# A change to a kernel

A Trainium2 kernel in raw Bass. Each change is traced through the code before it is run; then its result is given, and at the end why.

## The inputs

From the reference program:

~~~python
D_MODEL = 2048
BATCH = 1
SEQ = 256
DEPTH = 1
HEAD_DIM = 128
N_HEADS = D_MODEL // HEAD_DIM
H_A = N_HEADS // 2
H_B = N_HEADS - H_A
D_A = H_A * HEAD_DIM
D_B = H_B * HEAD_DIM
D_PROJ = 3 * D_A + 3 * D_B + H_B
DILATED_PATTERNS = ((128, 1), (512, 4), (2048, 16))
NUM_BUCKETS = 32
MAX_DISTANCE = 2048
FOX_BLOCK = 128
D_FF = ((8 * D_MODEL // 3 + 127) // 128) * 128
RMS_EPS = 1e-6
NEG_INF = -1e30
ATTN_SCALE = HEAD_DIM ** -0.5
kernel_name = "hybrid_dilated_fox_macaron"
_drawn_inputs = setup_inputs
def setup_inputs(seed: int = 0) -> dict:
    key = jax.random.key(seed)
    ks = jax.random.split(key, 17)
    f32 = jnp.float32
    def gain(k, shape):
        return (1.0 + 0.02 * jax.random.normal(k, shape)).astype(f32)
    x = jax.random.normal(ks[0], (BATCH, SEQ, D_MODEL), f32)
    ffn1_norm = gain(ks[1], (DEPTH, D_MODEL))
    ffn1_w_in = jax.random.normal(ks[2], (DEPTH, D_MODEL, 2 * D_FF), f32) * D_MODEL ** -0.5
    ffn1_w_out = jax.random.normal(ks[3], (DEPTH, D_FF, D_MODEL), f32) * D_FF ** -0.5
    mix_norm = gain(ks[4], (DEPTH, D_MODEL))
    w_in = jax.random.normal(ks[5], (DEPTH, D_MODEL, D_PROJ), f32) * D_MODEL ** -0.5
    q_norm_a = gain(ks[6], (DEPTH, HEAD_DIM))
    k_norm_a = gain(ks[7], (DEPTH, HEAD_DIM))
    q_norm_b = gain(ks[8], (DEPTH, HEAD_DIM))
    k_norm_b = gain(ks[9], (DEPTH, HEAD_DIM))
    forget_bias = (jnp.linspace(1.0, 4.0, H_B, dtype=f32)[None, :]
                   + 0.1 * jax.random.normal(ks[10], (DEPTH, H_B), f32))
    rel_bias_table = 0.5 * jax.random.normal(ks[11], (NUM_BUCKETS, H_A), f32)
    w_out = jax.random.normal(ks[12], (DEPTH, D_A + D_B, D_MODEL), f32) * (D_A + D_B) ** -0.5
    ffn2_norm = gain(ks[13], (DEPTH, D_MODEL))
    ffn2_w_in = jax.random.normal(ks[14], (DEPTH, D_MODEL, 2 * D_FF), f32) * D_MODEL ** -0.5
    ffn2_w_out = jax.random.normal(ks[15], (DEPTH, D_FF, D_MODEL), f32) * D_FF ** -0.5
    return {"x": x, "ffn1_norm": ffn1_norm, "ffn1_w_in": ffn1_w_in, "ffn1_w_out": ffn1_w_out,
            "mix_norm": mix_norm, "w_in": w_in, "q_norm_a": q_norm_a, "k_norm_a": k_norm_a,
            "q_norm_b": q_norm_b, "k_norm_b": k_norm_b, "forget_bias": forget_bias,
            "rel_bias_table": rel_bias_table, "w_out": w_out, "ffn2_norm": ffn2_norm,
            "ffn2_w_in": ffn2_w_in, "ffn2_w_out": ffn2_w_out}
def setup_inputs(seed=0):
    import zlib
    import numpy as np
    out = dict(_drawn_inputs(seed))
    spreads = {}
    factors = {'ffn1_norm': 6.069,
     'mix_norm': 6.224,
     'q_norm_a': 8.0,
     'k_norm_a': 8.0,
     'q_norm_b': 8.0,
     'k_norm_b': 8.0,
     'ffn2_norm': 7.337}
    for name, (base, spread) in spreads.items():
        noise = np.random.default_rng([zlib.crc32(name.encode()), seed]).standard_normal(out[name].shape)
        drawn = base * np.exp(spread * noise) if base else spread * noise
        out[name] = __import__('jax').numpy.asarray(drawn.astype(out[name].dtype))
    for name, factor in factors.items():
        out[name] = (out[name] * factor).astype(out[name].dtype)
    return out
~~~

## The kernel

This version passes the check below. Parts that the changes do not touch are left out, as marked.

~~~python
import math
from contextlib import ExitStack
import numpy as np
import concourse.bass as bass
from concourse import mybir
P = 128
D_MODEL, SEQ, HEAD_DIM = 2048, 256, 128
D_FF = ((8 * D_MODEL // 3 + 127) // 128) * 128
KT = D_MODEL // P
FT = D_FF // P
TB = SEQ // P
H_A = H_B = 8
N_HEADS = H_A + H_B
D_A = H_A * HEAD_DIM
EPS = 1e-6
SCALE = HEAD_DIM ** -0.5
MASKED = -1e30
NUM_BUCKETS, MAX_DISTANCE = 32, 2048
PATTERNS = ((128, 1), (512, 4), (2048, 16))
VEC = 384
W = 512
UNITS = -(-D_FF // W)
UNIT_W = [min(W, D_FF - W * j) for j in range(UNITS)]
IN_HALVES = KT // 2
N_OUT = D_MODEL // W
PASSES = 2
GROUPS = N_HEADS // 4
N_QKV = 3 * GROUPS
RAW_SLOTS, QKV_RAW_SLOTS, SLOTS, ACT_SLOTS = 6, 3, 4, 4
ACT_PAIRS = -(-FT // 2)
# ... lines 31 to 40 stand in the diff
        items += [("plain", next(plain)) for _ in range(LEADS[c][g])]
        for forms in (("T1", "B11"), ("T3", "T2"), ("B21", "B22"), ("T4",)):
            items += [("form", g, f) for f in forms]
            if forms != ("T4",):
                items.append(("plain", next(plain)))
    return items + [("plain", k) for k in plain]
OUT_ITEMS = [out_items(c) for c in range(PASSES)]
OUT_LEN = len(OUT_ITEMS[0])
# ... lines 49 to 54 stand in the diff
        if g or c:
            items = OUT_ITEMS[c][:OUT_ITEMS[c].index(("form", g - 1, "T4"))] if g else []
            done = sum(1 for it in items if it[0] == "plain")
            at.setdefault(-(-done // 2) + 1 if g else 1, []).append(g)
        else:
            at.setdefault(1, []).append(g)
    loads = []
    for i in range(ACT_PLAIN):
        loads.append(2 * OUT_GROUPS + i)
        for g in at.get(i, []):
            loads += [2 * g, 2 * g + 1]
    return loads
OUT_LOADS = [out_loads(c) for c in range(PASSES)]
IN, OUT = [0, 0], [0, 0]
IN_LEN = 2 * IN_HALVES + UNIT_HALVES * (UNITS - 1)
OUT[0] = IN[0] + IN_LEN
QKV = OUT[0] + PASSES * OUT_LEN
WO = QKV + N_QKV * IN_HALVES
IN[1] = WO + N_OUT * IN_HALVES
OUT[1] = IN[1] + IN_LEN
END = OUT[1] + PASSES * OUT_LEN
IN_P, OUT_P = [0, 0], [0, 0]
OUT_P[0] = 8 * UNITS
QKV_P = OUT_P[0] + PASSES * ACT_PAIRS
# ... lines 79 to 81 left out
END_P = OUT_P[1] + PASSES * ACT_PAIRS
def unit_half(u, j):
    return IN[u] + (2 * IN_HALVES + UNIT_HALVES * (j - 1) if j else 0)
def out_half(u, c, item):
    return OUT[u] + OUT_LEN * c + OUT_ITEMS[c].index(item)
def out_piece(u, c, q):
    return OUT_P[u] + ACT_PAIRS * c + OUT_LOADS[c].index(q)
def raw_slot(n):
    for u, end in ((0, QKV_P), (1, END_P)):
        if OUT_P[u] <= n < end:
            c, i = (n - OUT_P[u]) // ACT_PAIRS, (n - OUT_P[u]) % ACT_PAIRS
            q = OUT_LOADS[c][i] - 2 * OUT_GROUPS
# ... lines 94 to 105 left out
def layer(nc, io, out):
# ... lines 107 to 109 left out
    with ctx:
# ... lines 111 to 142 left out
        act = sb("act", [P, FT, SEQ])
# ... lines 144 to 154 left out
        aw_hi = sb("aw_hi", [P, ACT_SLOTS, 2, SEQ], f32r)
        aw_lo = sb("aw_lo", [P, ACT_SLOTS, 2, SEQ], f32r)
# ... lines 157 to 188 left out
        out_banks = [bank[4:6], bank[6:8], bank[0:2], bank[2:4]]
        vec_dram = nc.dram_tensor("bias_vector", (1, H_A * VEC), f32).ap()
        scratch = nc.dram_tensor("bias_vectors", (P, H_A * VEC), f32).ap()
        def unit_banks(j):
            return (bank[6], bank[7], bank[2], bank[3]) if j % 2 else (bank[0], bank[1], bank[2], bank[3])
        def x_turn_banks(s, n):
            if s == 0:
                return bank[4:6] if n % 2 == 0 else bank[6:8]
            if s == 1:
                return out_banks[n]
            return bank[4:6] if n == 3 else bank[0:2]
        def act_turn_banks(j):
            return bank[2:4] if j == UNITS - 1 else bank[4:6]
        def sem(name):
            return ctx.enter_context(nc.semaphore(name))
        raw_full = [sem(f"raw_full{s}") for s in range(RAW_SLOTS)]
        def piece_half(n, i, n_el):
            return raw[:, raw_slot(n), i * n_el:(i + 1) * n_el]
        def s_sum(f):
# ... lines 208 to 216 stand in the diff
            return raw[:, raw_slot(n), :].rearrange("p (k a f) -> p k a f", k=2, a=2)[:, :, col, :]
        def pair(tile):
            return tile.rearrange("p (k f) -> p k f", k=2)
        gs = [gset[:, 1 - c].rearrange("p b (f k t) -> p (b f) k t", f=2, k=2) for c in range(PASSES)]
        p_banks = [bank[0:4], bank[4:8]]
        weights_hi, weights_lo, weights_used = sem("weights_hi"), sem("weights_lo"), sem("weights_used")
        x_loaded = [sem(f"x_loaded{c}") for c in range(N_OUT)]
        gains_loaded, gains2_loaded, f_loaded, vec_loaded, mixer_loaded, vec_stored, vec_copied = (
            sem(n) for n in ("gains_loaded", "gains2_loaded", "f_loaded", "vec_loaded", "mixer_loaded", "vec_stored", "vec_copied"))
        small_set, ident_zero, ident_ready, table_warm = (sem(n) for n in ("small_set", "ident_zero", "ident_ready", "table_warm"))
        gains_psum, gains_ready, gqk_ready, vec_psum, vec_ready, wf_hi_ready, wf_ready, fT_ready = (
            sem(n) for n in ("gains_psum", "gains_ready", "gqk_ready", "vec_psum", "vec_ready", "wf_hi_ready", "wf_ready", "fT_ready"))
        x_updated, x_psum, x_hi, x_ready = (sem(n) for n in ("x_updated", "x_psum", "x_hi", "x_ready"))
        ss_done, xss_ready, xms_ready, rstd_ready = (sem(n) for n in ("ss_done", "xss_ready", "xms_ready", "rstd_ready"))
        silu_done, act_f_done, act_psum, act_copied, aw_hi_ready, aw_ready = (
            sem(n) for n in ("silu_done", "act_f_done", "act_psum", "act_copied", "aw_hi_ready", "aw_ready"))
        ga_hi, ga_ready, gs_summed, gs_hi, gs_ready, out_sums, p1_copied, p_joined = (
            sem(n) for n in ("ga_hi", "ga_ready", "gs_summed", "gs_hi", "gs_ready", "out_sums", "p1_copied", "p_joined"))
        xg_ready, s_summed, s_hi, s_ready = (sem(n) for n in ("xg_ready", "s_summed", "s_hi", "s_ready"))
# ... lines 236 to 249 left out
        def _(sp):
            def free(n):
                for u in range(2):
# ... lines 253 to 261 left out
                    if OUT_P[u] <= n < end:
                        c = (n - OUT_P[u]) // ACT_PAIRS
                        q = OUT_LOADS[c][(n - OUT_P[u]) % ACT_PAIRS]
                        item = ("form", q // 2, "T4") if q < 2 * OUT_GROUPS else ("plain", min(2 * q + 1, FT - 1))
                        return weights_lo, out_half(u, c, item) + 1
# ... lines 267 to 275 left out
            for u in range(2):
# ... lines 277 to 305 left out
                for c in range(PASSES):
                    for q in OUT_LOADS[c]:
                        t, tiles = 2 * q, min(2, FT - 2 * q)
# ... lines 309 to 328 left out
        def _(pool):
# ... lines 330 to 351 left out
            pool.wait_ge(weights_lo, out_half(0, PASSES - 1, ("form", OUT_GROUPS - 1, "T4")) + 1)
# ... lines 353 to 358 left out
            pool.wait_ge(weights_used, out_half(0, PASSES - 1, ("form", OUT_GROUPS - 1, "T4")) + 1)
# ... lines 360 to 370 left out
        def _(pe):
            mm = nc.tensor.matmul
            def half(h, banks, ks, w, stationary, k_total):
# ... lines 374 to 383 left out
                last.then_inc(weights_used, 1)
# ... lines 385 to 387 left out
            def x_turn(s, n):
                if s:
                    pe.wait_ge(x_updated, 8 * (s - 1) + 2 * (n + 1))
                else:
                    pe.wait_ge(x_loaded[n], 16)
                before = 16 * s + 4 * (n if s else n - 1)
                if before > 0:
                    pe.wait_ge(x_ready, before)
                banks = x_turn_banks(s, n)
                for i in range(4):
                    for b in range(TB):
                        last = nc.tensor.transpose(banks[i // 2][:, (i % 2) * SEQ + b * P:(i % 2) * SEQ + (b + 1) * P],
                                                   x[:, b, (4 * n + i) * P:(4 * n + i + 1) * P], ident[:])
                last.then_inc(x_psum, 1)
            def act_turn(u, j):
                pe.wait_ge(act_f_done, 2 * (UNITS * u + j + 1))
                if UNITS * u + j:
                    pe.wait_ge(act_copied, ACT_PAIRS * u + 2 * j)
# ... lines 406 to 417 left out
            def form(h, bank_out, stationary, w, start):
                for i in range(2):
# ... lines 420 to 427 left out
                    last.then_inc(weights_used, 1)
            def plain(h, k, banks, starts, w, last_k):
# ... lines 430 to 438 left out
                last.then_inc(weights_used, 1)
            def plain_unit(u):
                Y, V, Z, X = unit_banks(0)
                base, w, s = IN[u], UNIT_W[0], 2 * u
                for hh in range(IN_HALVES):
                    pe.wait_ge(x_ready, 16 * s + 2 * hh + 2)
                    plain(base + hh, 2 * hh, (Z, X), (True, True), w, KT - 1)
                    if u == 0 and hh < 3:
                        x_turn(0, hh + 1)
                    if u == 0 and hh == 7:
                        small_products()
                    if u == 1 and hh == 2:
                        x_turn(2, 3)
                for hh in range(IN_HALVES):
                    plain(base + IN_HALVES + hh, 2 * hh, (V, Y), (True, True), w, KT - 1)
            def unit(u, j):
# ... lines 455 to 468 left out
                for i in range(2):
                    plain(base + G0 + i, 2 * i, (Z, X), (False, True), w, -1)
# ... lines 471 to 475 left out
                for i in range(2):
                    plain(base + G1 + i, 4 + 2 * i, (Z, X), (False, False), w, 7)
# ... lines 478 to 480 left out
                for i in range(4):
                    plain(base + U0 + i, 2 * i, (V, Y), (False, False), w, 7)
            def ffn_out(u):
                for c in range(PASSES):
                    (C11, C21), (C12, C22) = out_banks[2 * c], out_banks[2 * c + 1]
                    P5, P1, P7, P6 = p_banks[c]
                    if c:
                        pe.wait_ge(p_joined, 8 * PASSES * u + 4)
                    else:
                        pe.wait_ge(act_copied, ACT_PAIRS * u + 2 * (UNITS - 1))
                    ends = OUT_LEN - 3 if u == 1 and c == 1 else OUT_LEN
                    for i, item in enumerate(OUT_ITEMS[c][:ends]):
                        h = OUT[u] + OUT_LEN * c + i
                        slot = h % SLOTS
                        if item[0] == "plain":
                            k = item[1]
                            a, a_in = act_slot(c, k)
                            pe.wait_ge(aw_ready, act_count(u, c, k))
                            pe.wait_ge(weights_lo, h + 1)
                            for b in range(TB):
                                tok = slice(b * P, (b + 1) * P)
                                st_hi, st_lo = aw_hi[:, a, a_in, tok], aw_lo[:, a, a_in, tok]
                                for n, bank_out in enumerate(((C11, C12), (C21, C22))[b]):
# ... lines 504 to 506 left out
                                    last = mm(bank_out[:], st_lo, hi, start=False, stop=k == FT - 1, skip_group_check=True)
                            last.then_inc(weights_used, 1)
                        else:
                            g, f = item[1], item[2]
                            if f == "T1":
                                pe.wait_ge(gs_ready, group(u, c, g) + 1)
                                if g == 0 and c == 0:
                                    pe.wait_ge(act_copied, ACT_PAIRS * u + 2 * UNITS)
                            if g == 0 and c and f in ("T1", "B11", "T3", "T2"):
                                pe.wait_ge(x_updated, 8 * 2 * u + 1 + ("T1", "B11", "T3", "T2").index(f))
                            if f == "B11":
                                pe.wait_ge(ga_ready, 2 * group(u, c, g) + 2)
                            pe.wait_ge(weights_lo, h + 1)
                            bank_out = {"T1": P5, "B11": P1, "T3": P7, "T2": P6, "B21": C11, "B22": C12, "T4": C21}[f]
                            blk0, blk1 = slice(0, P), slice(P, 2 * P)
                            for k in range(2):
                                if f in ("B11", "B21", "T4"):
                                    a, tok = (2 if f == "B11" else 3), (blk1 if f == "T4" else blk0)
                                    st_hi, st_lo = aw_hi[:, a, k, tok], aw_lo[:, a, k, tok]
                                else:
                                    form_s = ("T1", "T2", "T3", "B22").index(f)
                                    st_hi, st_lo = sfo[:, form_s, k, 0, :], sfo[:, form_s, k, 1, :]
                                hi, lo = whi[:, slot, k * W:(k + 1) * W], wlo[:, slot, k * W:(k + 1) * W]
                                own = f in ("T1", "B11", "T3", "T2")
                                mm(bank_out[:], st_hi, hi, start=own and g == 0 and k == 0, stop=False, skip_group_check=True)
                                mm(bank_out[:], st_hi, lo, start=False, stop=False, skip_group_check=True)
                                last = mm(bank_out[:], st_lo, hi, start=False, stop=own and g == OUT_GROUPS - 1 and k == 1,
                                          skip_group_check=True)
                            last.then_inc(weights_used, 1)
                        if c == 0 and i == 2:
                            act_turn(u, UNITS - 1)
                        if c and u == 0 and i in (OUT_LEN - 4, OUT_LEN - 2):
                            pe.wait_ge(p_joined, 8 + 4)
                            x_turn(1, (i - OUT_LEN + 4) // 2)
                if u:
                    pe.wait_ge(aw_ready, act_count(1, 1, FT - 1))
                for b in range(TB if u else 0):
                    tok = slice(b * P, (b + 1) * P)
                    for n in range(2):
                        for k in range(FT - 3, FT):
                            h = out_half(1, 1, ("plain", k))
                            slot, (a, a_in) = h % SLOTS, act_slot(1, k)
                            pe.wait_ge(weights_lo, h + 1)
                            st_hi, st_lo = aw_hi[:, a, a_in, tok], aw_lo[:, a, a_in, tok]
                            hi, lo = whi[:, slot, n * W:(n + 1) * W], wlo[:, slot, n * W:(n + 1) * W]
                            mm(out_banks[2 + n][b][:], st_hi, hi, start=False, stop=False, skip_group_check=True)
                            mm(out_banks[2 + n][b][:], st_hi, lo, start=False, stop=False, skip_group_check=True)
                            last = mm(out_banks[2 + n][b][:], st_lo, hi, start=False, stop=k == FT - 1, skip_group_check=True)
                        last.then_inc(bank_done, 1)
            def qk_turn(m, r):
                pe.wait_ge(qn_ready, 2 * (m + 1))
                if m or r:
                    pe.wait_ge(qkT_ready, 2 * m + r)
                for i in range(2):
                    for b in range(TB):
                        last = nc.tensor.transpose(turn_bank[:, i * SEQ + b * P:i * SEQ + (b + 1) * P],
# ... lines 563 to 622 left out
            def between(t):
                if t in (1, 2):
                    x_turn(1, 1 + t)
# ... lines 626 to 654 left out
            def out_projection():
                for p, (n, i) in enumerate(WO_ORDER):
# ... lines 657 to 661 left out
                    for c in range(3):
                        if p == WO_DONE[c] + 3:
                            x_turn(2, c)
# ... lines 665 to 669 left out
            x_turn(0, 0)
# ... lines 671 to 682 left out
        def _(act_e):
            A = nc.scalar.activation
            def loaded(n):
                act_e.wait_ge(raw_full[raw_slot(n)], RAW_FULL[n])
            def split(h, src, n_el):
                if h >= SLOTS:
                    act_e.wait_ge(weights_used, h - SLOTS + 1)
                A(whi[:, h % SLOTS, 0:n_el], src, ACT.Copy).then_inc(weights_hi, 1)
# ... lines 691 to 694 left out
            def x_split_hi(s, n, part=range(4)):
                act_e.wait_ge(x_psum, 4 * s + n + 1)
                banks = x_turn_banks(s, n)
                for i in part:
                    k = 4 * n + i
                    A(xs[:, k, 0, :], banks[i // 2][:, (i % 2) * SEQ:(i % 2 + 1) * SEQ], ACT.Copy,
                      scale=gains[:, 16 * s + k:16 * s + k + 1]).then_inc(x_hi, 1)
            def x_squares(s, n):
# ... lines 703 to 706 left out
                for b in range(TB):
                    if s or n:
                        act_e.wait_ge(ss_done, 8 * s + 2 * n + b - 1)
                    A(junk[:, b, :], x[:, b, n * W:(n + 1) * W], ACT.Square, accum_out=ss4[:, s, b, n:n + 1]).then_inc(ss_done, 1)
            def silu(u, j):
                Y, V, Z, X = unit_banks(j)
                w, s = UNIT_W[j], j % 2
                act_e.wait_ge(rstd_ready, 2 * u + 1)
                if j == 0:
                    act_e.wait_ge(weights_used, IN[u] + IN_HALVES)
                else:
                    act_e.wait_ge(gate_added, 2 * ((UNITS - 1) * u + j))
                for b in range(TB):
                    src = (Z, X)[b][:, 0:w] if j == 0 else gset[:, s, b, 0:w]
                    A(gset[:, s, b, 0:w], src, ACT.Silu, scale=rstd[:, 2 * u, b:b + 1]).then_inc(silu_done, 1)
            def act_copy(u, j):
                act_e.wait_ge(act_psum, UNITS * u + j + 1)
                if u == 0 and j == 5:
                    act_e.wait_ge(vec_stored, 16)
                tiles, banks = UNIT_W[j] // P, act_turn_banks(j)
                for i in range(0, tiles, 2):
                    n = min(2, tiles - i)
# ... lines 729 to 743 stand in the diff
                    c0, g0 = (c, g - 1) if g else (c - 1, OUT_GROUPS - 1)
                    act_e.wait_ge(weights_used, out_half(u, c0, ("form", g0, "T4")) + 1)
                else:
                    act_e.wait_ge(weights_used, unit_half(u, UNITS - 1) + B22 + 2)
                act_e.wait_ge(act_copied, ACT_PAIRS * u + 2 * g + 2)
                for i in range(2):
                    A(aw_hi[:, 2 + i, :, :], act[:, 4 * g + 2 * i:4 * g + 2 * i + 2, :], ACT.Copy).then_inc(ga_hi, 1)
            def group_form_hi(u, c, g):
                G = group(u, c, g)
                if g or c:
                    c0, g0 = (c, g - 1) if g else (c - 1, OUT_GROUPS - 1)
                    act_e.wait_ge(weights_used, out_half(u, c0, ("form", g0, "B22")) + 1)
                else:
                    act_e.wait_ge(weights_lo, OUT[u])
                act_e.wait_ge(gs_summed, 4 * G + 4)
                A(sfo[:, :, :, 0, :], gs[c], ACT.Copy).then_inc(gs_hi, 1)
            def copy_p1(u, c):
                act_e.wait_ge(weights_used, out_half(u, c, ("form", OUT_GROUPS - 1, "T2")) + 1)
                act_e.wait_ge(p_joined, 8 * (PASSES * u + c))
                A(p1s[:], p_banks[c][1][:], ACT.Copy).then_inc(p1_copied, 1)
# ... lines 764 to 770 left out
            def plain_unit(u):
                w2 = 2 * UNIT_W[0]
                for i in range(2 * IN_HALVES):
# ... lines 774 to 791 left out
                    if i == 13:
                        for f in range(4):
                            act_e.wait_ge(s_summed, 4 * u + (1, 3, 3, 4)[f])
                            A(sf[:, f, :, 0, :], s_sum(f), ACT.Copy).then_inc(s_hi, 1)
                    if i == 14:
                        silu(u, 0)
            def unit(u, j):
# ... lines 799 to 809 left out
                act_e.wait_ge(weights_used, base + T1 + 2)
                A(gset[:, s, 1, 0:w], Z[:, 0:w], ACT.Copy).then_inc(copied, 1)
                split(base + G0 + 1, piece_half(n + LOAD["G0"], 1, w2), w2)
                act_e.wait_ge(weights_used, base + B11 + 2)
                act_e.wait_ge(act_f_done, 2 * (UNITS * u + j))
                A(p1s[:, 0:w], Y[:, 0:w], ACT.Copy).then_inc(copied, 1)
# ... lines 816 to 822 left out
                act_e.wait_ge(weights_used, base + T2 + 2)
                A(gset[:, s, 0, 0:w], Y[:, 0:w], ACT.Copy).then_inc(copied, 1)
# ... lines 825 to 833 left out
                for i in range(2):
                    split(base + T4 + i, tsum[:, i * w2:(i + 1) * w2], w2)
                loaded(n + LOAD["U0"])
                for i in range(2):
                    split(base + U0 + i, piece_half(n + LOAD["U0"], i, w2), w2)
                loaded(n + LOAD["U1"])
                split(base + U0 + 2, piece_half(n + LOAD["U1"], 0, w2), w2)
                silu(u, j)
                split(base + U0 + 3, piece_half(n + LOAD["U1"], 1, w2), w2)
            def ffn_out(u):
                for c in range(PASSES):
                    for i, item in enumerate(OUT_ITEMS[c]):
                        h = OUT[u] + OUT_LEN * c + i
                        ahead = OUT_ITEMS[c][i:] + (OUT_ITEMS[c + 1] if c + 1 < PASSES else [])
                        if c == 0 and i == 6:
                            act_copy(u, UNITS - 1)
                        if len(ahead) > 3 and ahead[3][0] == "form" and ahead[3][2] == "T1":
                            group_form_hi(u, c if i + 3 < OUT_LEN else c + 1, ahead[3][1])
                        if len(ahead) > 1 and ahead[1][0] == "form" and ahead[1][2] == "T1":
# ... lines 853 to 859 stand in the diff
                        else:
                            g, f = item[1], item[2]
                            G, n0, n1 = group(u, c, g), out_piece(u, c, 2 * g), out_piece(u, c, 2 * g + 1)
                            if f in ("T1", "T3", "T2", "T4"):
                                act_e.wait_ge(out_sums, 4 * G + 1 + ("T1", "T3", "T2", "T4").index(f))
                            src = {"T1": pair(tsum[:, 0:2 * W]), "B11": quarter(n0, 0), "T3": quarter(n0, 1), "T2": quarter(n0, 0),
                                   "B21": quarter(n1, 0), "B22": quarter(n1, 1), "T4": pair(tsum[:, 2 * W:4 * W])}[f]
                            if h >= SLOTS:
                                act_e.wait_ge(weights_used, h - SLOTS + 1)
                            A(pair(whi[:, h % SLOTS, :]), src, ACT.Copy).then_inc(weights_hi, 1)
                        if i == OUT_ITEMS[c].index(("form", OUT_GROUPS - 1, "T4")) - 1:
                            copy_p1(u, c)
                        if c and i in (6, 9):
                            if u == 0:
                                x_squares(1, i // 3 - 2)
                            else:
                                store(i // 3 - 2)
            def head_squares(m):
                c = 3 * (m // 2) + m % 2
                act_e.wait_ge(weights_used, QKV + IN_HALVES * (c + 1))
# ... lines 880 to 883 left out
                for b in range(TB):
                    A(sq[:, b, :], acc[c % 2][b][:], ACT.Square, scale=rstd[:, 1, b:b + 1]).then_inc(sq_done, 1)
            def copy_qkT(m, r):
# ... lines 887 to 891 left out
                if m % 2:
                    A(kT[:, 2 * r:2 * r + 2, :], src, ACT.Copy, scale=gqk[:, g // 2:g // 2 + 1]).then_inc(qkT_ready, 1)
                else:
                    A(qT[:, 2 * r:2 * r + 2, :], src, ACT.Copy).then_inc(qkT_ready, 1)
            def copy_v(g):
                c = 3 * g + 2
                act_e.wait_ge(weights_used, QKV + IN_HALVES * (c + 1))
                if g:
                    act_e.wait_ge(o_psum, 4 * g)
                for b in range(TB):
                    A(vN[:, b, :], acc[c % 2][b][:], ACT.Copy, scale=rstd[:, 1, b:b + 1]).then_inc(v_ready, 1)
            def exps(head):
                act_e.wait_ge(nmax_ready, head + 1)
                q = head % 2
                for b in range(TB):
                    c = slice(b * P, b * P + (b + 1) * P)
                    last = A(prob[:, q, c], prob[:, q, c], ACT.Exp, bias=nmx[:, q, b:b + 1],
                             **({"accum_out": den[:, q, b:b + 1]} if head >= H_A else {}))
                last.then_inc(exp_ready, 1)
            def copy_probT(head):
                act_e.wait_ge(probT_psum, head + 1)
                A(probT[:, head % 2, :], probT_bank[:, 0:3 * P], ACT.Copy).then_inc(probT_ready, 1)
            def mix_split_hi(head):
                act_e.wait_ge(o_psum, head + 1)
                A(mix[:, head, 0, :], o_bank[:, 0:SEQ], ACT.Copy).then_inc(mix_hi, 1)
            def mixer(t):
# ... lines 918 to 921 left out
                if t == 7:
                    x_squares(1, 2)
                    act_e.wait_ge(f_loaded, 32)
                    A(wfs[:, :, 0, :], wf[:], ACT.Copy).then_inc(wf_hi_ready, 1)
                if t == 8:
                    x_squares(1, 3)
                if t == 11:
                    act_e.wait_ge(f_psum, 1)
                    A(fT[:], o_bank[0:2 * H_B, 0:SEQ], ACT.Copy).then_inc(fT_ready, 1)
# ... lines 931 to 941 left out
                if t == 13:
                    act_e.wait_ge(f_psum, 2)
                    A(f_low[:], o_bank[:, 0:2 * TB * H_B].rearrange("p (b a h) -> p b a h", b=TB, a=2)[:, :, 1, :],
                      ACT.Copy).then_inc(f_copied, 1)
                if t == 14:
                    act_e.wait_ge(f_m_ready, 2)
                    A(f_e[:], f_m[:], ACT.Exp).then_inc(f_exped, 1)
                    act_e.wait_ge(f_exped, 1)
                    A(f_e[:], f_e[:], ACT.Ln, bias=1.0).then_inc(f_logged, 1)
# ... lines 951 to 960 left out
            A(junk[:, 0, 0:1], warm[:], ACT.Square).then_inc(table_warm, 1)
# ... lines 962 to 985 left out
        def _(dve):
            V = nc.vector
            def split(h, src, n_el):
                dve.wait_ge(weights_hi, h + 1)
                V.tensor_tensor(wlo[:, h % SLOTS, 0:n_el], src, whi[:, h % SLOTS, 0:n_el].bitcast(f32),
                                ALU.subtract).then_inc(weights_lo, 1)
            def mixer_split(t):
                split(QKV + t, piece_half(QKV_P + t // 2, t % 2, 2 * W), 2 * W)
            def x_split_lo(s, n, part=range(4)):
                banks = x_turn_banks(s, n)
                for i in part:
                    k = 4 * n + i
                    dve.wait_ge(x_hi, 16 * s + 4 * n + 2 * (i // 2) + 2)
                    V.scalar_tensor_tensor(xs[:, k, 1, :], banks[i // 2][:, (i % 2) * SEQ:(i % 2 + 1) * SEQ],
                                           gains[:, 16 * s + k:16 * s + k + 1], xs[:, k, 0, :].bitcast(f32),
                                           ALU.mult, ALU.subtract).then_inc(x_ready, 1)
# ... lines 1002 to 1005 left out
            def form_sums(u):
# ... lines 1007 to 1010 left out
                V.tensor_tensor(A21, A11, A21, ALU.subtract).then_inc(s_summed, 1)
                V.tensor_tensor(A11, A22, A11, ALU.subtract).then_inc(s_summed, 1)
                dve.wait_ge(s_summed, 4 * u + 3)
                V.tensor_tensor(A12, A12, A11, ALU.subtract).then_inc(s_summed, 1)
            def form_splits(u):
                for f in range(4):
                    dve.wait_ge(s_hi, 4 * u + f + 1)
                    V.tensor_tensor(sf[:, f, :, 1, :], s_sum(f), sf[:, f, :, 0, :].bitcast(f32), ALU.subtract).then_inc(s_ready, 1)
# ... lines 1019 to 1022 left out
                V.tensor_scalar(xms[:, s, :], xss[:, s, :], 1.0 / D_MODEL, EPS, ALU.mult, ALU.add).then_inc(xms_ready, 1)
            def x_update(done, banks, n, factor):
                dve.wait_ge(weights_used, done)
                if factor == 0.5:
                    dve.wait_ge(p_joined, 8 * (PASSES * (done in (OUT[1] + OUT_LEN, END)) + n // 2 + 1))
                for b in range(TB):
                    V.scalar_tensor_tensor(x[:, b, n * W:(n + 1) * W], banks[b][:], factor, x[:, b, n * W:(n + 1) * W],
                                           ALU.mult, ALU.add).then_inc(x_updated, 1)
            def swiglu(u, j):
                Y, V_, Z, X = unit_banks(j)
                U, w, s = UNITS * u + j, UNIT_W[j], j % 2
                dve.wait_ge(weights_used, unit_half(u, j + 1) if j + 1 < UNITS else OUT[u])
                dve.wait_ge(rstd_ready, 2 * u + 1)
                dve.wait_ge(silu_done, 2 * U + 2)
                V.scalar_tensor_tensor(gset[:, s, 1, 0:w], Y[:, 0:w], rstd[:, 2 * u, 1:2], gset[:, s, 1, 0:w],
                                       ALU.mult, ALU.mult).then_inc(act_f_done, 1)
                if j:
                    V.tensor_tensor(p1s[:, 0:w], V_[:, 0:w], p1s[:, 0:w], ALU.add).then_inc(c11_done, 1)
                    dve.wait_ge(c11_done, (UNITS - 1) * u + j)
                up0 = p1s if j else V_
# ... lines 1043 to 1051 stand in the diff
                    V.tensor_tensor(aw_lo[:, 2 + i, :, :], act[:, 4 * g + 2 * i:4 * g + 2 * i + 2, :], aw_hi[:, 2 + i, :, :].bitcast(f32),
                                    ALU.subtract).then_inc(ga_ready, 1)
            def group_form_sums(u, c, g):
                G, t, S = group(u, c, g), 4 * g, gs[c]
                A11, A21, A12, A22 = act[:, t:t + 2, 0:P], act[:, t:t + 2, P:2 * P], act[:, t + 2:t + 4, 0:P], act[:, t + 2:t + 4, P:2 * P]
                dve.wait_ge(act_copied, ACT_PAIRS * u + 2 * g + 2)
                dve.wait_ge(act_psum, UNITS * (u + 1) - 1 + c)
                if G:
                    dve.wait_ge(gs_ready, G)
                if G and g == 0:
                    dve.wait_ge(p_joined, 8 * PASSES * u)
                V.tensor_tensor(S[:, 0], A21, A22, ALU.add).then_inc(gs_summed, 1)
                V.tensor_tensor(S[:, 2], A11, A21, ALU.subtract).then_inc(gs_summed, 1)
                dve.wait_ge(gs_summed, 4 * G + 1)
                V.tensor_tensor(S[:, 1], S[:, 0], A11, ALU.subtract).then_inc(gs_summed, 1)
                dve.wait_ge(gs_summed, 4 * G + 3)
                V.tensor_tensor(S[:, 3], A12, S[:, 1], ALU.subtract).then_inc(gs_summed, 1)
            def group_form_lo(u, c, g):
                dve.wait_ge(gs_hi, group(u, c, g) + 1)
                V.tensor_tensor(sfo[:, :, :, 1, :], gs[c], sfo[:, :, :, 0, :].bitcast(f32), ALU.subtract).then_inc(gs_ready, 1)
            def out_sum(u, c, g, f):
                G, n0, n1 = group(u, c, g), out_piece(u, c, 2 * g), out_piece(u, c, 2 * g + 1)
                B11, B12, B21, B22 = quarter(n0, 0), quarter(n0, 1), quarter(n1, 0), quarter(n1, 1)
                if f == "T1":
                    full(n0)
                    full(n1)
                    V.tensor_tensor(pair(tsum[:, 0:2 * W]), B12, B11, ALU.subtract).then_inc(out_sums, 1)
                if f == "T3":
                    dve.wait_ge(out_sums, 4 * G + 1)
                    V.tensor_tensor(B12, B22, B12, ALU.subtract).then_inc(out_sums, 1)
                if f == "T2":
                    dve.wait_ge(out_sums, 4 * G + 2)
                    dve.wait_ge(weights_lo, out_half(u, c, ("form", g, "B11")) + 1)
                    V.tensor_tensor(B11, B12, B11, ALU.add).then_inc(out_sums, 1)
                if f == "T4":
                    dve.wait_ge(out_sums, 4 * G + 3)
                    V.tensor_tensor(pair(tsum[:, 2 * W:4 * W]), B21, B11, ALU.subtract).then_inc(out_sums, 1)
            def join(u, c, step):
                J = 8 * (PASSES * u + c)
                P5, P1, P7, P6 = p_banks[c]
                u2, u3 = gset[:, 1 - c, 0, :], gset[:, 1 - c, 1, :]
                def onto_x(b, n, src, behind):
                    part = x[:, b, (2 * c + n) * W:(2 * c + n + 1) * W]
                    if behind:
                        dve.wait_ge(p_joined, J + behind)
                    V.scalar_tensor_tensor(part, src, 0.5, part, ALU.mult, ALU.add).then_inc(p_joined, 1)
                if step == 0:
                    dve.wait_ge(p1_copied, PASSES * u + c + 1)
                    dve.wait_ge(gs_ready, group(u, c, OUT_GROUPS - 1) + 1)
                    V.tensor_tensor(u2, P6[:], p1s[:], ALU.add).then_inc(p_joined, 1)
                if step == 1:
                    dve.wait_ge(p_joined, J + 1)
                    V.tensor_tensor(u3, P7[:], u2, ALU.add).then_inc(p_joined, 1)
                if step == 2:
                    onto_x(0, 1, P5[:], 0)
                    onto_x(1, 1, P5[:], 0)
                if step == 3:
                    onto_x(0, 0, p1s[:], 0)
                    onto_x(1, 0, u3, 2)
                if step == 4:
                    onto_x(0, 1, u2, 3)
                if step == 5:
                    onto_x(1, 1, u3, 4)
# ... lines 1115 to 1128 left out
            def sum_t1(u, j):
# ... lines 1130 to 1134 left out
                V.tensor_tensor(tsum[:, 0:4 * w], whole(n + LOAD["B12"], w), whole(n + LOAD["B11"], w),
                                ALU.subtract).then_inc(sums_done, 1)
            def sum_t3(u, j):
# ... lines 1138 to 1140 left out
                V.tensor_tensor(whole(n + LOAD["B12"], w), whole(n + LOAD["B22"], w), whole(n + LOAD["B12"], w),
                                ALU.subtract).then_inc(sums_done, 1)
# ... lines 1143 to 1148 left out
            def sum_t4(u, j):
                n, w = IN_P[u] + 8 * j, UNIT_W[j]
                dve.wait_ge(sums_done, 4 * ((UNITS - 1) * u + j - 1) + 3)
                V.tensor_tensor(tsum[:, 0:4 * w], whole(n + LOAD["B21"], w), whole(n + LOAD["B11"], w),
                                ALU.subtract).then_inc(sums_done, 1)
# ... lines 1154 to 1178 left out
            def unit(u, j):
# ... lines 1180 to 1199 left out
                dve.wait_ge(weights_used, base + T3 + 2)
# ... lines 1201 to 1205 left out
                dve.wait_ge(weights_used, base + G1 + 2)
# ... lines 1207 to 1209 left out
                split(base + U0, piece_half(n + LOAD["U0"], 0, w2), w2)
                dve.wait_ge(weights_used, base + B22 + 2)
                dve.wait_ge(copied, 3 * first + 3)
                V.tensor_tensor(gset[:, s, 0, 0:w], Z[:, 0:w], gset[:, s, 0, 0:w], ALU.add).then_inc(gate_added, 1)
                split(base + U0 + 1, piece_half(n + LOAD["U0"], 1, w2), w2)
                split(base + U0 + 2, piece_half(n + LOAD["U1"], 0, w2), w2)
                if j + 1 < UNITS:
                    sum_t1(u, j + 1)
                split(base + U0 + 3, piece_half(n + LOAD["U1"], 1, w2), w2)
                if j + 1 < UNITS:
                    sum_t3(u, j + 1)
            def ffn_out(u):
                for c in range(PASSES):
                    t4 = OUT_ITEMS[c].index(("form", OUT_GROUPS - 1, "T4"))
                    for i, item in enumerate(OUT_ITEMS[c]):
                        h = OUT[u] + OUT_LEN * c + i
                        if c == 0 and i == 3:
                            swiglu(u, UNITS - 1)
                        if c and i in (3, 5):
# ... lines 1229 to 1235 stand in the diff
                            g, f = item[1], item[2]
                            n0, n1 = out_piece(u, c, 2 * g), out_piece(u, c, 2 * g + 1)
                            src = {"T1": pair(tsum[:, 0:2 * W]), "B11": quarter(n0, 0), "T3": quarter(n0, 1), "T2": quarter(n0, 0),
                                   "B21": quarter(n1, 0), "B22": quarter(n1, 1), "T4": pair(tsum[:, 2 * W:4 * W])}[f]
                            dve.wait_ge(weights_hi, h + 1)
                            V.tensor_tensor(pair(wlo[:, h % SLOTS, :]), src, pair(whi[:, h % SLOTS, :]).bitcast(f32),
                                            ALU.subtract).then_inc(weights_lo, 1)
                        ahead = OUT_ITEMS[c][i + 1:] + (OUT_ITEMS[c + 1] if c + 1 < PASSES else [])
                        for d, item1 in enumerate(ahead[:4]):
                            if item1[0] == "form" and item1[2] == "T1":
                                c1, g1 = (c if i + 1 + d < OUT_LEN else c + 1), item1[1]
                                if d == 3:
                                    group_form_sums(u, c1, g1)
                                if d == 2:
                                    group_form_lo(u, c1, g1)
                                if d == 1:
                                    out_sum(u, c1, g1, "T1")
                                if d == 0:
                                    group_act_lo(u, c1, g1)
                        if item[0] == "form" and item[2] == "T1":
                            out_sum(u, c, item[1], "T3")
                        if i > 1 and OUT_ITEMS[c][i - 1][-1] == "B11":
                            out_sum(u, c, OUT_ITEMS[c][i - 1][1], "T2")
                        if i > 1 and OUT_ITEMS[c][i - 1][-1] == "T2":
                            out_sum(u, c, OUT_ITEMS[c][i - 1][1], "T4")
                        if t4 < i <= t4 + 6:
                            join(u, c, i - t4 - 1)
                        if c and i < 6 - (OUT_LEN - 1 - T4_ENDS[0]):
                            join(u, 0, OUT_LEN - 1 - T4_ENDS[0] + i)
            def head_sums(m):
                dve.wait_ge(sq_done, 2 * (m + 1))
                V.reduce_sum(hss[:], sq[:].rearrange("p b (i d) -> p b i d", i=4), AX.X).then_inc(hss_ready, 1)
                dve.wait_ge(hss_ready, m + 1)
                V.tensor_scalar(hms[:], hss[:], 1.0 / HEAD_DIM, EPS, ALU.mult, ALU.add).then_inc(hms_ready, 1)
            def head_norm(m):
                c = 3 * (m // 2) + m % 2
                dve.wait_ge(hr_ready, m + 1)
                V.tensor_tensor(hsc[:], hr[:], rstd[:, 1, :].rearrange("p (b a) -> p b a", a=1).to_broadcast([P, TB, 4]),
                                ALU.mult).then_inc(hsc_ready, 1)
                dve.wait_ge(hsc_ready, m + 1)
                if m:
                    dve.wait_ge(qk_psum, 2 * m)
                for b in range(TB):
                    V.tensor_tensor(qn[:, b, :].rearrange("p (i d) -> p i d", i=4), acc[c % 2][b][:].rearrange("p (i d) -> p i d", i=4),
                                    hsc[:, b, :].rearrange("p (i a) -> p i a", a=1).to_broadcast([P, 4, HEAD_DIM]),
                                    ALU.mult).then_inc(qn_ready, 1)
            def forget_gate():
                dve.wait_ge(f_copied, 1)
                V.tensor_tensor(f_r[:], o_bank[:, 0:2 * TB * H_B].rearrange("p (b a h) -> p b a h", b=TB, a=2)[:, :, 0, :],
                                f_low[:], ALU.add).then_inc(f_added, 1)
                dve.wait_ge(f_added, 1)
# ... lines 1287 to 1292 left out
            def forget_tiles(pair):
# ... lines 1294 to 1298 left out
                for h in (2 * pair, 2 * pair + 1):
                    dve.wait_ge(row_psum, h + 1)
                    for b in range(TB):
                        lo, hi = b * P, b * P + (b + 1) * P
                        last = V.scalar_tensor_tensor(dmat[:, H_A + h, lo:hi], (logit_bank, probT_bank)[h % 2][:, 0:(b + 1) * P],
                                                      ncum[:, b, h:h + 1], causal[:, lo:hi], ALU.subtract, ALU.add)
# ... lines 1305 to 1335 left out
            def mix_split_lo(head):
                dve.wait_ge(mix_hi, head + 1)
                V.tensor_tensor(mix[:, head, 1, :], o_bank[:, 0:SEQ], mix[:, head, 0, :].bitcast(f32), ALU.subtract).then_inc(mix_ready, 1)
            def mixer(t):
# ... lines 1340 to 1346 left out
                if t == 7:
                    dve.wait_ge(wf_hi_ready, 1)
                    V.tensor_tensor(wfs[:, :, 1, :], wf[:], wfs[:, :, 0, :].bitcast(f32), ALU.subtract).then_inc(wf_ready, 1)
# ... lines 1350 to 1394 left out
            dve.wait_ge(p_joined, 8 * PASSES * 2)
# ... lines 1396 to 1432 left out
~~~

## The check

Each version is built for the chip and then run in the instruction-level simulator with its race detector on. The run must end, and the outputs must be finite and agree with the reference within bounds. A version can fail by a data race, a semaphore race, a deadlock, NaN or inf, wrong values, a read of memory that it has not written, or a refusal by the build. The simulator fills memory that was never written with NaN and refuses most reads of bytes that still belong to an earlier tile. The race detector takes semaphore waits and drains, with what follows from them, as order. Queue order serves between TensorE's matmuls and transposes, except in the row-tile case below; on another engine it does not order a compute instruction's write after an earlier compute instruction's read, whatever the distance. It also counts as data races, when nothing orders them, two engines on one PSUM bank and 32-partition quadrant, reads included; two matmuls from different row tiles of one tiling mode into one bank and quadrant; and two Pool instructions in which different Q7 cores both read or both write the same 16 partitions, the cores being counted from each operand's start partition. A wait on an engine's compute instruction covers its earlier compute instructions. Most reads of SBUF or PSUM bytes last written under another tensor's name are refused, padding included.

## Change 1, to the kernel above

~~~diff
--- before.py
+++ after.py
@@ -31,10 +31,10 @@
 T1, B11, G0, T2, B21, T3, G1, B22, T4, U0 = 0, 2, 4, 6, 8, 10, 12, 14, 16, 18
 UNIT_HALVES = 22
 LOAD = {"B11": 0, "B12": 1, "B22": 2, "G0": 3, "B21": 4, "G1": 5, "U0": 6, "U1": 7}
-OUT_GROUPS = 3
+OUT_GROUPS = 4
 OUT_PLAIN = 4 * OUT_GROUPS
 FORMS = ("T1", "B11", "T3", "T2", "B21", "B22", "T4")
-LEADS = ((8, 5, 5), (6, 5, 5))
+LEADS = ((6, 2, 2, 2), (5, 2, 2, 2))
 def out_items(c):
     items, plain = [], iter(range(OUT_PLAIN, FT))
     for g in range(OUT_GROUPS):
@@ -49,6 +49,7 @@
 T4_ENDS = [items.index(("form", OUT_GROUPS - 1, "T4")) for items in OUT_ITEMS]
 ACT_PLAIN = ACT_PAIRS - 2 * OUT_GROUPS
 PLAIN_TILES = FT - OUT_PLAIN
+PLAIN_PAIRS = -(-PLAIN_TILES // 2)
 def out_loads(c):
     at = {}
     for g in range(OUT_GROUPS):
@@ -208,9 +209,9 @@
             k, b = ((4, 1), (0, 0), (0, 1), (4, 0))[f]
             return xg[:, k:k + 4, b * P:(b + 1) * P]
         def act_slot(c, k):
-            return divmod((c * PLAIN_TILES + k) % 4, 2)
+            return divmod((c * 2 * PLAIN_PAIRS + k - OUT_PLAIN) % 4, 2)
         def act_count(u, c, k):
-            return PLAIN_TILES * (PASSES * u + c) + k - OUT_PLAIN + 1
+            return PLAIN_PAIRS * (PASSES * u + c) + (k - OUT_PLAIN) // 2 + 1
         def group(u, c, g):
             return OUT_GROUPS * (PASSES * u + c) + g
         def quarter(n, col):
@@ -729,15 +730,16 @@
                     A(act[:, 4 * j + i:4 * j + i + n, :], banks[i // 2][:, 0:n * SEQ].rearrange("p (k s) -> p k s", k=n),
                       ACT.Copy).then_inc(act_copied, 1)
             def act_hi(u, c, k):
+                n = min(2, FT - k)
                 a, a_in = act_slot(c, k)
-                act_e.wait_ge(act_copied, ACT_PAIRS * u + k // 2 + 1)
+                act_e.wait_ge(act_copied, ACT_PAIRS * u + (k + n - 1) // 2 + 1)
                 if k >= OUT_PLAIN + 4:
-                    act_e.wait_ge(weights_used, out_half(u, c, ("plain", k - 4)) + 1)
+                    act_e.wait_ge(weights_used, out_half(u, c, ("plain", k - 3)) + 1)
                 elif c:
-                    act_e.wait_ge(weights_used, out_half(u, c - 1, ("plain", k - 4 + PLAIN_TILES)) + 1)
+                    act_e.wait_ge(weights_used, out_half(u, c - 1, ("plain", FT - 1)) + 1)
                 else:
                     act_e.wait_ge(weights_used, unit_half(u, UNITS - 1) + B22 + 2)
-                A(aw_hi[:, a, a_in, :], act[:, k, :], ACT.Copy).then_inc(aw_hi_ready, 1)
+                A(aw_hi[:, a, 0:n, :], act[:, k:k + n, :], ACT.Copy).then_inc(aw_hi_ready, 1)
             def group_act_hi(u, c, g):
                 G = group(u, c, g)
                 if g or c:
@@ -853,7 +855,8 @@
                             group_act_hi(u, c, ahead[1][1])
                         if item[0] == "plain":
                             k = item[1]
-                            act_hi(u, c, k)
+                            if (k - OUT_PLAIN) % 2 == 0:
+                                act_hi(u, c, k)
                             n = out_piece(u, c, k // 2)
                             loaded(n)
                             split(h, piece_half(n, k % 2, 2 * W), 2 * W)
@@ -1043,9 +1046,10 @@
                 V.scalar_tensor_tensor(gset[:, s, 0, 0:w], up0[:, 0:w], rstd[:, 2 * u, 0:1], gset[:, s, 0, 0:w],
                                        ALU.mult, ALU.mult).then_inc(act_f_done, 1)
             def act_lo(u, c, k):
+                n = min(2, FT - k)
                 a, a_in = act_slot(c, k)
                 dve.wait_ge(aw_hi_ready, act_count(u, c, k))
-                V.tensor_tensor(aw_lo[:, a, a_in, :], act[:, k, :], aw_hi[:, a, a_in, :].bitcast(f32), ALU.subtract).then_inc(aw_ready, 1)
+                V.tensor_tensor(aw_lo[:, a, 0:n, :], act[:, k:k + n, :], aw_hi[:, a, 0:n, :].bitcast(f32), ALU.subtract).then_inc(aw_ready, 1)
             def group_act_lo(u, c, g):
                 for i in range(2):
                     dve.wait_ge(ga_hi, 2 * group(u, c, g) + i + 1)
@@ -1229,7 +1233,8 @@
                             x_update(OUT[u] + OUT_LEN, out_banks[(i - 3) // 2], (i - 3) // 2, 0.5)
                         if item[0] == "plain":
                             k = item[1]
-                            act_lo(u, c, k)
+                            if (k - OUT_PLAIN) % 2 == 0:
+                                act_lo(u, c, k)
                             n = out_piece(u, c, k // 2)
                             split(h, piece_half(n, k % 2, 2 * W), 2 * W)
                         else:
~~~

### Trace

1. Hunks in order.
- `OUT_GROUPS` goes from 3 to 4 and `LEADS` to `((6,2,2,2),(5,2,2,2))`. This moves `OUT_PLAIN`, `OUT_ITEMS`, `OUT_LEN`, `T4_ENDS`, `OUT_LOADS` and the half numbers after `OUT[0]`.
- `PLAIN_PAIRS` is new.
- `act_slot` and `act_count` count pairs, touching aw_hi/aw_lo slots 0 and 1 and the semaphores `aw_hi_ready` and `aw_ready`.
- `act_hi` does two tiles at once, with altered waits on `act_copied` and `weights_used`.
- ACT's `ffn_out` calls it for even offsets only.
- `act_lo` does two tiles at once.
- DVE's `ffn_out` calls it for even offsets only.

2. Constants. 8*2048//3 = 5461, so D_FF = 5504 and FT = 43. UNITS = 11, the last width is 384, and ACT_PAIRS = 22. Before: OUT_PLAIN 12, 31 plain tiles, OUT_LEN = 31+21 = 52. After: OUT_PLAIN 16, 27 plain tiles, PLAIN_PAIRS 14, OUT_LEN = 27+28 = 55.

3. Item order. Each group takes its lead plus three plains between forms. Pass 0 uses 12+12 = 24 plains up to the last T4, which sits at index 24+28-1 = 51, leaving three plains at 52..54. Pass 1 uses 11+12 = 23, so its last T4 is at index 50, leaving four plains (k = 39..42) at 51..54. Both passes have 55 items.

4. Do the pair slots line up? `(c * 28 + k - 16) % 4` gives k=16 (0,0), k=17 (0,1), k=18 (1,0), k=42 (1,0). Pairs start at `a_in` 0, and `aw_hi[:, a, 0:n, :]` has the shape of `act[:, k:k + n, :]`, with n=1 at k=42. Slots 2 and 3 stay with the groups. The shapes agree.

5. Can a pair overwrite operands in use? k=20 replaces tiles 16 and 17 and waits for `("plain", k - 3)`, which is plain 17. k=42 replaces 38 and waits for 39. In pass 1, k=16 and k=18 wait for plain 42 of pass 0, whose weights and stationary copies ACT has already produced. For u=1, c=1, plain 39 is at index 51, inside `[:ends]` with ends = 52, so that wait is reachable. DVE's write of aw_lo follows `aw_hi_ready`, which inherits these waits. The line `out_half(u, c, ("plain", k - 3)) + 1` closes this.

6. Counts. `act_count(0,0,16)` = 1, `act_count(0,0,42)` = 14, `act_count(1,1,42)` = 56. One increment comes per pair, 14 per pass and four passes, so 56 is reached. `act_copied` for k=40 is 41//2+1 = 21 and for k=42 is 22, which are the two copies of the last unit. `act_copy(u, UNITS - 1)` at item 6 precedes both.

7. Does the shorter lead of pass 0 starve anything? T1 is at index 6. DVE issues `group_form_sums` at i=2, ACT `group_form_hi` at i=3 after its wait for `gs_summed`, and DVE `group_form_lo` at i=3 after swiglu. PE's T1 waits for 22 copies; act_turn runs after item 2, fed by swiglu at DVE i=3, and ACT copies at i=6. No cycle. gs[0] is gset[:,1], while unit 10 uses gset[:,0], so the early sums do not hit swiglu's tile.

8. Later groups have T4, plain, plain, T1. The sums fall at T1-4, form hi at T1-3 waiting for B22 at T1-5, act hi at T1-1 waiting for T4 at T1-3, and `out_sum` T1 at T1-2. Each awaited half is already split by then. `out_loads` puts group 1 of pass 0 at position 6, groups 2 and 3 at 8 and 11; pass 1 gives 5, 8, 10, all under 14. The body of `raw_slot` is left out, so slot reuse is not settled here.

9. Joins of pass 0. `if t4 < i <= t4 + 6` gives steps 0, 1, 2 at i = 52, 53, 54. Then `i < 6 - (OUT_LEN - 1 - T4_ENDS[0])` is i < 3, giving `join(u, 0, 3 + i)` for steps 3, 4, 5. Increments are 1+1+2, then 2+1+1, total 8. PE enters pass 1 on 4, reached after step 2, when P6, P7 and P5 are read and P1 was copied. Pass 0 closes.

10. x_update at pass 1 i=3 wants `p_joined` 8, reached at i=2. PE's T1 at index 5 wants `x_updated` 1, given at i=3; bank 4 is read first. Closed.

11. Joins of pass 1. Here t4 = 50 and the loop ends at i = 54, so i = 51, 52, 53, 54 runs steps 0, 1, 2, 3 only. Steps 4 and 5 need i = 55 and 56. Is there a carry-over? The second condition calls `join(u, 0, ...)`, pass 0 only. Before the change pass 1 used 16+9 = 25 of 31 plains, leaving six, exactly the six steps. So no tail call after the loop was needed there, and the diff adds none.

12. Consequence in numbers for u=0. Pass 0 leaves 8; pass 1 adds 1+1+2+2 = 6, so `p_joined` stops at 14. PE's waits inside pass 1 (`8 + 4` after items 51 and 53) are met once DVE does step 2 at i=53. ACT needs only index 49 used to split index 53, so this does not block. The last columns' `x_update` with factor 0.5 and n = 2 waits for 8*(0+1+1) = 16. All `p_joined` increments printed are in `join`, on DVE itself, so DVE would stop at 14. The call for n = 2, 3 is in left-out lines, but every x column needs it.

13. Independent of that call, the printed `dve.wait_ge(p_joined, 8 * PASSES * 2)` asks 32, while four passes give at most 8+6+8+6 = 28. Also `group_form_sums` for u=1, g=0 waits for `8 * PASSES * u` = 16, against 14. DVE would wait on increments that only DVE could make.

14. Weighing. Pair slots, counts and wait targets of the activation split hold. The raw slot reuse is unseen, but the positions leave order intact. The certain fault is pass 1 having four trailing plains for six join steps: `p_joined` falls two short on every schedule, and DVE waits for ever, first around the end of the first FFN. The forecast is a hang, before any wrong output can be compared.

Verdict before the run: it deadlocks (chance of passing: 3 in 100).

### Result

The version deadlocked.

~~~text
DeadlockException: Deadlock detected!
simulate(): machine quiescent with 21 timeline(s) still parked — deadlock:
  core 0 I-11491: parked on SemWait { wait: SyncWait { sync_type: semaphore, id: 133, ant_name: Some("x_psum"), wait_mode: sem_ge_imm, wait_value: Some(7), wait_reg: None }, receive_overhead_ns: 8 }
  core 0 I-14687: parked on SemWait { wait: SyncWait { sync_type: semaphore, id: 153, ant_name: Some("p_joined"), wait_mode: sem_ge_imm, wait_value: Some(16), wait_reg: None }, receive_overhead_ns: 7 }
  core 0 I-385: parked on SemWait { wait: SyncWait { sync_type: semaphore, id: 107, ant_name: Some("weights_lo"), wait_mode: sem_ge_imm, wait_value: Some(352), wait_reg: None }, receive_overhead_ns: 0 }
  core 0 I-4520: parked on SemWait { wait: SyncWait { sync_type: semaphore, id: 132, ant_name: Some("x_updated"), wait_mode: sem_ge_imm, wait_value: Some(6), wait_reg: None }, receive_overhead_ns: 12 }
  core 0 I-809: parked on SemWait { wait: SyncWait { sync_type: semaphore, id: 138, ant_name: Some("xms_ready"), wait_mode: sem_ge_imm, wait_value: Some(2), wait_reg: None }, receive_overhead_ns: 35 }
[cut]
~~~

## Trying a fix

Steps 11 to 13 of the trace hold: `I-14687` is parked on `p_joined` at 16 because pass 1 skips join steps 4 and 5 and stops at 14. A repair supplies those steps after pass 1's items; both passes of both FFNs then give eight. The message is cut.

~~~diff
--- before.py
+++ after.py
@@ -1268,4 +1268,6 @@
                         if c and i < 6 - (OUT_LEN - 1 - T4_ENDS[0]):
                             join(u, 0, OUT_LEN - 1 - T4_ENDS[0] + i)
+                for step in range(OUT_LEN - 1 - T4_ENDS[1], 6):
+                    join(u, 1, step)
             def head_sums(m):
                 dve.wait_ge(sq_done, 2 * (m + 1))
~~~

The new range is 4, 5, so `p_joined` reaches 16 after the first FFN and 32 after the second. The tail reads `gset`, waits only for J+3 and J+4, and needs nothing from PE, so it closes no cycle. The last item's weights are already split. The main risk is a second fault that the hang hid: the mixer and second FFN have not been shown to run with four groups, and raw slot reuse there rests on left-out lines. Chance of passing: 84 in 100.

The patched version passed the check.

The run confirms that steps 4 and 5 were the missing increments, and that the mixer and second FFN run with four groups; the patched version was not run on a chip. The patch cures the fault and keeps the change whole. It gives up only the interleaving of those two steps with weight splits. Setting pass 1's first lead in `LEADS` to 3 would also leave six items after the last T4; no run tested that.

## Why change 1 failed

The rule is the code's own arithmetic: a pass needs one item after its last T4 for each join step, or another place that runs the rest. Before the change, pass 1's last T4 stood at index 45 of 52, leaving exactly six items, so no tail was needed. The Trainium skill's page on debugging hangs lists unsatisfiable semaphore waits as a cause of hangs, so a chip would hang too (not run).

The trace in hindsight. The forecast of a deadlock was right, and steps 11 and 12 decided it. Step 13's later shortfalls also follow from the code; the failing run never got that far. Step 12 rested on the left-out call of `x_update` for n = 2. The message's wait for 16, which step 13's `group_form_sums` would also give, settles it together with the wait for `x_updated` 6. Step 12's claim that PE's `8 + 4` waits are met is supported by ACT's wait for `x_psum` 7. Step 8 left raw slot reuse open, and step 14's "the positions leave order intact" goes beyond it. The deadlock does not settle that, while the patched version, which keeps the same item lists, came through the check.

To carry over. When a change to group counts or leads moves the last form in an item list, count the items left after it against the steps scheduled on those items, and sum the semaphore increments against the later waits.
